# A change to a kernel

A Trainium2 kernel in raw Bass. Each change is traced through the code before it is run; then its result is given, and at the end why.

## The inputs

From the reference program:

~~~python
D_MODEL = 1024
BATCH = 1
SEQ = 2048
DEPTH = 1
HEAD_DIM = 64
RET_WIDTH = D_MODEL // 4
RET_HEADS = RET_WIDTH // HEAD_DIM
RET_CHUNK = 128
CONV_WIDTH = D_MODEL // 4
CONV_K = 3
NSA_WIDTH = D_MODEL // 2
NSA_HEADS = NSA_WIDTH // HEAD_DIM
NSA_KV_GROUPS = 2
NSA_HPG = NSA_HEADS // NSA_KV_GROUPS
NSA_KV_WIDTH = NSA_KV_GROUPS * HEAD_DIM
CMP_LEN = 32
CMP_STRIDE = 16
SLC_LEN = 64
SLC_TOPK = 8
SLC_QBLOCK = 32
WIN_LEN = 256
WIN_QBLOCK = 128
MIX_WIDTH = RET_WIDTH + CONV_WIDTH + NSA_WIDTH
D_FF = 4 * D_MODEL
XPOS_BASE = 10000.0
EPS = 1e-6
NEG_INF = -1e30
FORCE_BONUS = 1e4
IN_WIDTHS = (RET_WIDTH,) * 4 + (CONV_WIDTH,) * 3 + (NSA_WIDTH,) + (NSA_KV_WIDTH,) * 6 + (3 * NSA_HEADS,)
IN_WIDTH = sum(IN_WIDTHS)
kernel_name = 'hybrid_retnet_shortconv_nsa_block'
_drawn_inputs = setup_inputs
def setup_inputs(seed: int = 0) -> dict:
    key = jax.random.key(seed)
    ks = jax.random.split(key, 18)
    f32 = jnp.float32
    def nrm(k, shape, scale):
        return jax.random.normal(k, shape, f32) * scale
    return {
        'x': nrm(ks[0], (BATCH, SEQ, D_MODEL), 1.0),
        'norm_mix': 1.0 + nrm(ks[1], (DEPTH, D_MODEL), 0.05),
        'w_in': nrm(ks[2], (DEPTH, D_MODEL, IN_WIDTH), D_MODEL ** -0.5),
        'conv_w': nrm(ks[3], (DEPTH, CONV_K, CONV_WIDTH), CONV_K ** -0.5),
        'nsa_q_norm': 1.0 + nrm(ks[4], (DEPTH, HEAD_DIM), 0.05),
        'nsa_k_norm': 1.0 + nrm(ks[5], (DEPTH, HEAD_DIM), 0.05),
        'cmp_pe_k': nrm(ks[6], (DEPTH, CMP_LEN, HEAD_DIM), 0.1),
        'cmp_w1_k': nrm(ks[7], (DEPTH, CMP_LEN * HEAD_DIM, HEAD_DIM), (CMP_LEN * HEAD_DIM) ** -0.5),
        'cmp_w2_k': nrm(ks[8], (DEPTH, HEAD_DIM, HEAD_DIM), HEAD_DIM ** -0.5),
        'cmp_pe_v': nrm(ks[9], (DEPTH, CMP_LEN, HEAD_DIM), 0.1),
        'cmp_w1_v': nrm(ks[10], (DEPTH, CMP_LEN * HEAD_DIM, HEAD_DIM), (CMP_LEN * HEAD_DIM) ** -0.5),
        'cmp_w2_v': nrm(ks[11], (DEPTH, HEAD_DIM, HEAD_DIM), HEAD_DIM ** -0.5),
        'w_out': nrm(ks[12], (DEPTH, MIX_WIDTH, D_MODEL), MIX_WIDTH ** -0.5),
        'norm_mlp': 1.0 + nrm(ks[13], (DEPTH, D_MODEL), 0.05),
        'w_up': nrm(ks[14], (DEPTH, D_MODEL, D_FF), D_MODEL ** -0.5),
        'w_down': nrm(ks[15], (DEPTH, D_FF, D_MODEL), D_FF ** -0.5),
    }
def setup_inputs(seed=0):
    import zlib
    import numpy as np
    out = dict(_drawn_inputs(seed))
    spreads = {}
    factors = {'nsa_q_norm': 8.0, 'nsa_k_norm': 8.0, 'cmp_pe_k': 8.0, 'cmp_pe_v': 3.375}
    for name, (base, spread) in spreads.items():
        noise = np.random.default_rng([zlib.crc32(name.encode()), seed]).standard_normal(out[name].shape)
        drawn = base * np.exp(spread * noise) if base else spread * noise
        out[name] = jnp.asarray(drawn.astype(out[name].dtype))
    for name, factor in factors.items():
        out[name] = (out[name] * factor).astype(out[name].dtype)
    return out
~~~

## The kernel

This version passes the check below. Parts that the changes do not touch are left out, as marked.

~~~python
from contextlib import ExitStack
import numpy as np
import concourse.bass as bass
from concourse import mybir
ALU = mybir.AluOpType
ACT = mybir.ActivationFunctionType
F32 = mybir.dt.float32
F32R = mybir.dt.float32r
BF16 = mybir.dt.bfloat16
AX_X = mybir.AxisListType.X
P = 128
BANK = 512
EPS = 1e-6
class Space:
    def __init__(self, nc, stack, phase):
        self.nc, self.stack, self.phase = nc, stack, phase
    def sb(self, name, shape, dt=F32):
        return self.stack.enter_context(self.nc.sbuf_tensor(f"{self.phase}_{name}", shape, dt))
    def ps(self, name, shape, dt=F32):
        return self.stack.enter_context(self.nc.psum_tensor(f"{self.phase}_{name}", shape, dt))
    def sem(self, name):
# ... lines 22 to 28 stand in the diff
    HALVES = 2
    TT = S // P // HALVES
    NB = 9
# ... lines 32 to 38 left out
    with ExitStack() as stack:
        m = Space(nc, stack, "proj")
        ident = m.sb("ident", [P, P])
        gain = m.sb("gain", [P, D])
        neg_half = m.sb("neg_half", [P, 1])
# ... lines 44 to 52 stand in the diff
        w_hi = m.sb("w_hi", [P, RING, KT, BW], F32R)
# ... lines 54 to 69 left out
        w_lo_done = m.sem("w_lo_done")
# ... lines 71 to 76 stand in the diff
            return {1: (1, None), 3: (None, NB + 1), 4: (2, None)}.get(t, (None, None))
        @block.sync
        def _(sp):
# ... lines 80 to 90 left out
            sp.dma_start(ident[:, :], identity).then_inc(const_in, 16)
            sp.dma_start(gain[:, :], norm_mix.partition_broadcast(P)).then_inc(const_in, 16)
# ... lines 93 to 109 left out
        def _(act):
# ... lines 111 to 119 left out
            def square(n):
# ... lines 121 to 123 left out
                nc.scalar.activation(squares[:, n % 2, :], xt[:, n % XR, :], ACT.Square,
                                     accum_out=sum_sq[:, n % 2:n % 2 + 1]).then_inc(squared, 1)
            def high(n):
                act.wait_ge(transposed, n + 1)
                c = n % TT * P
                for g in range(GB):
# ... lines 130 to 140 stand in the diff
                for t in range(TT):
                    high(first + t)
# ... lines 143 to 148 left out
                if half == 1:
                    split_hi(NB + 2, 2, NB // RING)
# ... lines 151 to 158 stand in the diff
                                        ALU.subtract).then_inc(w_lo_done, 1)
            nc.gpsimd.memset(neg_half[:, :], -0.5).then_inc(const_set, 1)
            pool.wait_ge(const_set, 1)
            def root(n):
# ... lines 163 to 166 left out
                nc.gpsimd.tensor_scalar(mean_sq[:, b:b + 1], sum_sq[:, b:b + 1], 1.0 / D, EPS,
                                        ALU.mult, ALU.add).then_inc(mean_done, 1)
                pool.wait_ge(mean_done, n + 1)
                nc.gpsimd.tensor_tensor(rstd[:, b:b + 1], mean_sq[:, b:b + 1], neg_half[:, :],
                                        ALU.pow).then_inc(rstd_done, 1)
            for half in range(HALVES):
                first = half * TT
# ... lines 174 to 253 left out
            def transpose(n):
                pe.wait_ge(normed, n + 1)
                if n >= 2:
                    pe.wait_ge(lo_done, n - 1)
                for k in range(KT):
                    mm = nc.tensor.transpose(tp[n % 2 * GB + k // 4][:, k % 4 * P:k % 4 * P + P],
                                             xn[:, n % 2, k * P:(k + 1) * P], ident[:, :])
                mm.then_inc(transposed, 1)
# ... lines 262 to 285 left out
    def link(instruction):
        count[0] += 1
        instruction.then_inc(done, 1)
        eng.wait_ge(done, count[0])
    return link
MASKED = -1e30
HEAD = 64
RET_HEADS = 4
GROUPS = 2
HPG = 4
NSA_HEADS = GROUPS * HPG
STRIDE, CMP_LEN, SLC_LEN, TOPK = 16, 32, 64, 8
# ... lines 298 to 301 left out
NG = 3072
# ... lines 303 to 308 stand in the diff
class Constants:
# ... lines 310 to 316 stand in the diff
        self.decay = m.sb("decay", [P, RET_HEADS, P])
        self.row_decay = m.sb("row_decay", [P, 3, RET_HEADS])
# ... lines 319 to 321 left out
        self.kz = m.sb("kz", [P, RET_HEADS, P])
# ... lines 323 to 327 left out
CMP, SLC, WIN = 0, 1, 2
NBLKS = 32
VCOLS = {CMP: HEAD + NBLKS, WIN: VROWS, SLC: VROWS}
# ... lines 331 to 337 stand in the diff
def merge(a, b):
# ... lines 339 to 348 left out
class Plan:
    def __init__(self, tiles):
        units = tiles * GROUPS
        first = self.front(0) + self.select(0) + self.front(1) + self.selected_maxima(0)
# ... lines 353 to 386 left out
                self.values_n[s[1:]] = len(self.values_n)
# ... lines 388 to 395 stand in the diff
        assert sorted(p[1:] for p in order if p[0] == "*") == sorted(PIECES)
        assert [p for p in order if p[0] != "*"] == list(CMP_PIECES)
# ... lines 398 to 416 left out
    def front(self, u):
# ... lines 418 to 420 left out
        steps += [("scores", u, CMP, 0), ("row", u, WIN), ("values", u, CMP, 0), ("post", u, CMP),
                  ("scores", u, WIN, window[0])]
# ... lines 423 to 429 stand in the diff
    NW = (S - CMP_LEN) // STRIDE + 1
    KINDS = 2
    PAIRS = CMP_LEN // 2
# ... lines 433 to 446 stand in the diff
        kz, zk, v_s, v_w = consts.kz, consts.zk, consts.v_s, consts.v_w
        ka_s, ka_w = consts.ka_s, consts.ka_w
        neg_half = m.sb("neg_half", [P, 16])
# ... lines 450 to 456 stand in the diff
        qqT = m.sb("qqT", [P, RET_HEADS, P])
# ... lines 458 to 471 stand in the diff
        rstd = m.sb("rstd", [P, NSA_HEADS + 2 * GROUPS])
        qn = m.sb("qn", [P, NSA_HEADS, HEAD])
# ... lines 474 to 476 left out
        def last_slot(tensors):
            with ExitStack() as opening:
# ... lines 479 to 503 stand in the diff
        cmp_rstd = m.sb("cmp_rstd", [P, GROUPS])
        part_max = m.sb("part_max", [P, HPG, NT // 4])
# ... lines 506 to 519 stand in the diff
        front_ps = m.ps("front", [P, BANK])
        prep_ps = m.ps("prep", [P, BANK])
        turn_banks = score_ps + maxima_ps + selected_ps
        kc = weighted[:, 0:2, :]
# ... lines 524 to 530 stand in the diff
        conv_in = m.sem("conv_taps_in")
# ... lines 532 to 538 stand in the diff
        turn_read_dve = m.sem("turn_read_dve")
        bias_sum = m.sem("bias_sum")
        bias_set = m.sem("bias_set")
# ... lines 542 to 546 left out
        cmp_squares = m.sem("cmp_squares")
        cmp_powered = m.sem("cmp_powered")
# ... lines 549 to 552 left out
        tile_in = m.sems("tile_in", 2)
        mixed_stored = m.sems("mixed_stored", QR)
# ... lines 555 to 570 left out
        pool_mixed = m.sem("pool_mixed")
# ... lines 572 to 578 stand in the diff
        maxima_read = m.sem("maxima_read")
# ... lines 580 to 582 left out
        lift_done = {SLC: m.sem("lift_selected_done"), WIN: m.sem("lift_window_done")}
        turn_sum = {SLC: m.sem("turn_selected_sum"), WIN: m.sem("turn_window_sum")}
# ... lines 585 to 591 left out
        def tile_loaded(eng, i):
            eng.wait_ge(tile_in[i % 2], 16 * LOADS * (i // 2 + 1))
# ... lines 594 to 602 left out
        def _(sp):
            def load(i):
                b, rows = i % 2, slice(i * P, (i + 1) * P)
# ... lines 606 to 611 left out
                if i >= SR:
# ... lines 613 to 619 stand in the diff
                    cut = s if i == 0 else 0
# ... lines 621 to 633 stand in the diff
            load(1)
            for g in range(GROUPS):
                sp.dma_start(cmp_v[:, g, HEAD:], tables["overlap"]).then_inc(overlap_in, 16)
            load(2)
            for i in range(NT):
# ... lines 639 to 642 left out
                sp.dma_start(mixed_out[i * P:(i + 1) * P, :], mixed[:, i % QR, :]).then_inc(mixed_stored[i % QR], 16)
            for b in range(QR):
                sp.wait_ge(mixed_stored[b], 16 * len(range(b, NT, QR)))
        @block.gpsimd
        def _(pool):
# ... lines 648 to 653 left out
            nc.gpsimd.memset(selection[:, :], 0.0).then_inc(cleared, 1)
# ... lines 655 to 657 left out
            def mask(tensor, pattern, base, channel):
                link(nc.gpsimd.memset(tensor[:, :], 0.0))
                link(nc.gpsimd.affine_select(out=tensor[:, :], in_=tensor[:, :], compare_op=ALU.is_ge,
# ... lines 661 to 667 stand in the diff
                link(nc.gpsimd.affine_select(out=ident_bf[:, :], in_=ident_bf[:, :], compare_op=ALU.not_equal,
                                             fill=1.0, base=0, pattern=[[-1, P]], channel_multiplier=1))
# ... lines 670 to 673 left out
            def bc(ap, n):
                return ap.unsqueeze(2).to_broadcast([P, ap.shape[1], n])
            for i in range(NT):
                b, qr = i % 2, i % QR
# ... lines 678 to 708 left out
                link(nc.gpsimd.tensor_scalar(mean[:, :], ssq[:, :], 1.0 / HEAD, EPS, ALU.mult, ALU.add))
                nc.gpsimd.tensor_tensor(rstd[:, :], mean[:, :], neg_half[:, 0:NSA_HEADS + 2 * GROUPS],
# ... lines 711 to 716 stand in the diff
                    link(nc.gpsimd.tensor_tensor(taps[:, k, :], src[:, 0:CW], src[:, CW:], ALU.mult))
# ... lines 718 to 728 stand in the diff
                pool.wait_ge(o_ready, i + 1)
                nc.gpsimd.tensor_tensor(o_sq[:, :, :], o_ret[:, :, :], o_ret[:, :, :], ALU.mult).then_inc(o_squared, 1)
# ... lines 731 to 735 left out
                nc.gpsimd.tensor_tensor(mixed[:, qr, 0:RW], o_sq[:, :, :].rearrange("p h d -> p (h d)"),
# ... lines 737 to 754 stand in the diff
                    piece = step[2]
                    if piece.startswith("turn"):
# ... lines 757 to 764 left out
                    elif piece.startswith("first"):
                        j = int(piece[6:])
                        act.wait_ge(bias_set, 1)
                        act.wait_ge(first_sum, j + 1)
                        nc.scalar.activation(pre[:, j, 0:NW], front_ps[:, j * P:j * P + NW], ACT.Identity,
                                             bias=bias[:, j:j + 1]).then_inc(cmp_biased, 1)
# ... lines 771 to 832 left out
                elif kind == "weights":
                    act.wait_ge(cmp_max_ready, u + 1)
                    if u >= 1:
                        act.wait_ge(score_sum, plan.scores_n[u - 1, CMP, 0] + 1)
                        act.wait_ge(front_read, 2 * u - 1)
                    for h in range(HPG):
                        exp = nc.scalar.activation(cmp_weights[:, h, :], front_ps[:, h * P:(h + 1) * P], ACT.Exp,
                                                   bias=neg_max[:, CMP, h:h + 1], accum_out=cmp_sum[:, h:h + 1])
# ... lines 841 to 848 left out
                elif kind == "row":
                    branch = step[2]
                    n = plan.scores_n[u, branch, "row"]
                    qr, g = u // GROUPS % QR, u % GROUPS
# ... lines 853 to 859 stand in the diff
                    act.wait_ge(score_sum, n + 1)
                    if p >= PR:
                        act.wait_ge(probs_used, plan.values_n[plan.probs_by[p - PR]] + 1)
                    if step[2] == CMP:
                        ins = nc.scalar.copy(probs[:, p % PR, :], score_ps[n % 2][:, :])
                    else:
                        ins = nc.scalar.activation(probs[:, p % PR, :], score_ps[n % 2][:, :], ACT.Exp)
                    ins.then_inc(score_read, 1)
# ... lines 868 to 874 stand in the diff
            link(nc.vector.memset(ka_w[64:, :, :].bitcast(F32), 0.0))
            link(nc.vector.memset(ka_w[MAX_ROW:MAX_ROW + 1, :, :].bitcast(F32), 1.0))
            nc.vector.memset(ka_s[MAX_ROW:MAX_ROW + 1, :, :].bitcast(F32), 1.0).then_inc(blocks_set, 1)
            dve.wait_ge(cleared, 1)
# ... lines 879 to 897 stand in the diff
# ... lines 898 to 903 left out
                    elif piece == "silu":
                        dve.wait_ge(cmp_exp, KINDS)
# ... lines 906 to 909 left out
                    elif piece == "second":
# ... lines 911 to 914 left out
                        link(nc.vector.tensor_tensor(cmp_sq[0:NW, :, :], kc[0:NW, :, :], kc[0:NW, :, :], ALU.mult))
                        nc.vector.tensor_reduce(cmp_ssq[0:NW, :], cmp_sq[0:NW, :, :], AX_X, ALU.add)\
                            .then_inc(cmp_squares, 1)
                        link(nc.vector.tensor_copy(cmp_v[0:NW, :, 0:HEAD], out[:, 1, :, :]))
                        link(nc.vector.memset(qa_w[64:, QR - 1, :, :].bitcast(F32), 0.0))
                    elif piece == "normalise":
                        dve.wait_ge(cmp_powered, 1)
                        link(nc.vector.tensor_tensor(kc[0:NW, :, :], kc[0:NW, :, :],
                                                     cmp_rstd[0:NW, :].unsqueeze(2).to_broadcast([NW, GROUPS, HEAD]),
# ... lines 924 to 928 left out
                        nc.vector.tensor_copy(pack[0:NW, :, 0:HEAD], kc[0:NW, :, :]).then_inc(packed, 1)
                    elif piece == "pack":
                        dve.wait_ge(pack_turned, 1)
                        nc.vector.tensor_copy(cmp_k[:, :, :],
                                              score_ps[1][:, 0:GROUPS * P].rearrange("p (g n) -> p g n", g=GROUPS))\
                            .then_inc(keys_set, 1)
                        dve.wait_ge(keys_set, 1)
                elif kind == "prep":
                    i, piece = step[1:]
                    b, qr = i % 2, i % QR
                    if piece == "sums":
# ... lines 940 to 942 left out
# ... lines 943 to 951 stand in the diff
# ... lines 952 to 1021 left out
                elif kind == "selected":
                    qr, g = u // GROUPS % QR, u % GROUPS
                    dve.wait_ge(select_sum, u + 1)
                    nc.vector.tensor_copy(qa_s[64:64 + NBLK, qr, g * HPG:(g + 1) * HPG, :],
                                          front_ps[64:64 + NBLK, BANK - P:].unsqueeze(1)
                                          .to_broadcast([NBLK, HPG, P])).then_inc(rows_set, 1)
                elif kind == "post":
                    branch = step[2]
                    i, g = divmod(u, GROUPS)
                    qr = i % QR
# ... lines 1032 to 1037 left out
                    dst = mixed[:, qr, 2 * RW + g * HPG * HEAD:2 * RW + (g + 1) * HPG * HEAD]\
                        .rearrange("p (h d) -> p h d", h=HPG)
# ... lines 1040 to 1061 stand in the diff
                            dve.wait_ge(select_sum, u)
                        nc.vector.tensor_scalar(selection[:, 64:64 + NBLK], chosen[:, :], -1e38, MASKED,
                                                ALU.is_gt, ALU.mult).then_inc(sel_ready, 1)
# ... lines 1065 to 1074 stand in the diff
                        if branch == SLC:
                            add.then_inc(nsa_mixed, 1)
# ... lines 1077 to 1080 left out
        def _(pe):
            pe.wait_ge(cleared, 1)
            pe.wait_ge(ident_in, 16)
            for step in plan.steps:
                kind, u = step[0], step[1]
                i, g = divmod(u, GROUPS)
                qr = i % QR
# ... lines 1088 to 1099 stand in the diff
                        q = int(piece[5:])
# ... lines 1101 to 1110 left out
                    elif piece.startswith("first"):
                        j = int(piece[6:])
# ... lines 1113 to 1119 stand in the diff
                    elif piece == "second":
# ... lines 1121 to 1131 left out
                if kind == "prep":
# ... lines 1133 to 1137 left out
                    if name != FILLS[0]:
# ... lines 1139 to 1144 stand in the diff
                            mm = nc.tensor.transpose(prep_ps[:, h * P:(h + 1) * P], (qq if name == "qq" else kz)[:, h, :],
# ... lines 1146 to 1210 left out
                elif kind == "select":
                    pe.wait_ge(sel_ready, u + 1)
                    pe.wait_ge(front_read, 2 * u + 2)
                    nc.tensor.transpose(front_ps[:, BANK - P:], selection[:, :], ident[:, :]).then_inc(select_sum, 1)
                elif kind == "row":
                    branch = step[2]
# ... lines 1217 to 1225 stand in the diff
                    bank = score_ps[n % 2]
                    if n >= 2:
                        pe.wait_ge(score_read, n - 1)
                    if branch == CMP:
# ... lines 1230 to 1232 left out
                        mm.then_inc(score_sum, 1)
# ... lines 1234 to 1284 left out
def output_phase(nc, mixed, x, w_out, identity, x2):
    S, D = x.shape
# ... lines 1287 to 1293 left out
        ident = m.sb("ident", [P, P])
# ... lines 1295 to 1297 left out
        mt = m.sb("mixed", [P, 2, M])
# ... lines 1299 to 1413 left out
            def transpose(i, b):
                pe.wait_ge(mixed_in[b], i * 8 + 16)
                pe.wait_ge(lo_done, i + (b + 1))
                for k in range(KT):
                    mm = nc.tensor.transpose(tp[b * GB + k // 4][:, k % 4 * P:k % 4 * P + P],
                                             mt[:, b, k * P:(k + 1) * P], ident[:, :])
                mm.then_inc(transposed, 1)
# ... lines 1421 to 1449 left out
def mlp_phase(nc, x2, norm_mlp, w_up, w_down, identity, out):
    S, D = x2.shape
# ... lines 1452 to 1455 left out
    GROUPS = S // T
    FB = 2 * P
    FT = FB // P
    NB = FF // FB
    CB = D // BANK
    GB = D // BANK
    SUMS = TT * CB
# ... lines 1463 to 1465 left out
        ident = m.sb("ident", [P, P])
        gain = m.sb("gain", [P, D])
        neg_half = m.sb("neg_half", [P, 1])
        y = m.sb("y", [P, 2, TT, D])
        xn = m.sb("x_normed", [P, TT, D])
        squares = m.sb("squares", [P, TT, D], BF16)
        sum_sq = m.sb("sum_sq", [P, TT])
        mean_sq = m.sb("mean_sq", [P, TT])
        rstd = m.sb("rstd", [P, TT])
# ... lines 1475 to 1724 left out
            def transpose(g, t):
                pe.wait_ge(normed, g * TT + t + 1)
                if g * TT + t >= 1:
                    pe.wait_ge(lo_done, g * TT + t)
                for k in range(KT):
                    mm = nc.tensor.transpose(tp[k // 4][:, k % 4 * P:k % 4 * P + P],
                                             xn[:, t, k * P:(k + 1) * P], ident[:, :])
                mm.then_inc(transposed, 1)
# ... lines 1733 to 1763 left out
def shape_tables(S, D):
# ... lines 1765 to 1783 left out
    t_blk = (np.arange(S) // SLC_LEN)[:, None]
# ... lines 1785 to 1791 stand in the diff
def pair_rows(kinds):
    return np.ascontiguousarray(np.stack([pe.reshape(CMP_LEN // 2, P).T for pe in kinds], axis=1))
def build_layer(nc, a, out):
    _, S, D = a["x"].shape
    N = a["w_in"].shape[2]
    x = a["x"][0]
    z = nc.dram_tensor("z_scratch", (S, N), F32, kind="Internal").ap()
# ... lines 1799 to 1812 stand in the diff
    import concourse.bacc as bacc
# ... lines 1814 to 1825 left out
~~~

## The check

Each version is built for the chip and then run in the instruction-level simulator with its race detector on. The run must end, and the outputs must be finite and agree with the reference within bounds. A version can fail by a data race, a semaphore race, a deadlock, NaN or inf, wrong values, a read of memory that it has not written, or a refusal by the build. The simulator fills memory that was never written with NaN and refuses most reads of bytes that still belong to an earlier tile.

## Change 1, to the kernel above

~~~diff
--- before.py
+++ after.py
@@ -22,7 +22,7 @@
         return self.stack.enter_context(self.nc.semaphore(f"{self.phase}_{name}"))
     def sems(self, name, n):
         return [self.sem(f"{name}{i}") for i in range(n)]
-def projection_phase(nc, x, norm_mix, w_in, identity, z):
+def projection_phase(nc, x, norm_mix, w_in, identity, z, early, early_sources):
     S, D = x.shape
     N = w_in.shape[1]
     KT = D // P
@@ -44,9 +44,8 @@
         xt = m.sb("x_tile", [P, XR, D])
         xn = m.sb("x_normed", [P, 2, D])
         squares = m.sb("squares", [P, 2, D], BF16)
-        sum_sq = m.sb("sum_sq", [P, 2])
-        mean_sq = m.sb("mean_sq", [P, 2])
-        rstd = m.sb("rstd", [P, 2])
+        roots = m.sb("roots", [P, 6])
+        sum_sq, mean_sq, rstd = roots[:, 0:2], roots[:, 2:4], roots[:, 4:6]
         h_hi = m.sb("hT_hi", [P, KT, TT * P], F32R)
         h_lo = m.sb("hT_lo", [P, KT, TT * P], F32R)
         w_raw = m.sb("w_raw", [P, RING, KT, BW])
@@ -71,6 +70,8 @@
         product = m.sem("product")
         copied = m.sem("copied")
         z_free = m.sems("z_free", ZR)
+        early_cleared = m.sem("early_cleared")
+        early_in = m.sem("early_in")
         w_view = w_in.rearrange("(k p) n -> p k n", p=P)
         block = stack.enter_context(nc.Block())
         def split_after(t):
@@ -130,11 +131,23 @@
                     copy = nc.scalar.copy(h_hi[:, 4 * g:4 * g + 4, c:c + P],
                                           tp[n % 2 * GB + g][:, :].rearrange("p (k c) -> p k c", c=P))
                 copy.then_inc(hi_done, 1)
+            def load_early():
+                w1, w2, pairs = early
+                w1_rows, w2_rows, pair_rows = early_sources
+                act.wait_ge(early_cleared, 1)
+                act.dma_start(pairs[:, :, :], pair_rows).then_inc(early_in, 16)
+                for j in range(2):
+                    act.dma_start(w1[:, j, :, :], w1_rows[j].rearrange("(a p) e -> p a e", p=P)).then_inc(early_in, 16)
+                    for g in range(2):
+                        rows = slice(g * P // 2, (g + 1) * P // 2)
+                        act.dma_start(w2[rows, j, rows], w2_rows[j]).then_inc(early_in, 16)
             act.sem_inc(product, RING * TT)
             for n in range(XR):
                 load_x(n)
             for half in range(HALVES):
                 first = half * TT
+                if half == 1:
+                    load_early()
                 square(first)
                 square(first + 1)
                 split_hi(half * NB, 0, half * NB // RING)
@@ -151,8 +164,10 @@
                 with act.Fori(0, NB // RING - 1) as r:
                     for u in range(RING):
                         split_hi(r * RING + (half * NB + RING + u), u, r + (half * NB // RING + 1))
+            act.wait_ge(early_in, 16 * 7)
         @block.gpsimd
         def _(pool):
+            nc.gpsimd.memset(early[1][:, :, :], 0.0).then_inc(early_cleared, 1)
             def split_lo(n, u):
                 pool.wait_ge(w_hi_done, n + 1)
                 nc.gpsimd.tensor_tensor(w_lo[:, u, :, :], w_raw[:, u, :, :], w_hi[:, u, :, :].bitcast(F32),
@@ -303,6 +318,7 @@
 WIN_TILES = 256 // P + 1
 WR = WIN_TILES + 1
 QR = 3
+PR = 6
 MAX_ROW = 96
 VROWS = HEAD + 2
 BLOCK_ROWS = 64
@@ -310,7 +326,6 @@
     def __init__(self, m, S, conv_width):
         self.ident = m.sb("ident", [P, P])
         self.ident_bf = m.sb("ident_bf", [P, P], BF16)
-        self.ones = m.sb("ones", [P, P], F32R)
         self.cmp_mask = m.sb("cmp_mask", [P, S], BF16)
         self.causal = m.sb("causal", [P, P], BF16)
         self.beyond = m.sb("beyond", [P, P], BF16)
@@ -331,7 +346,7 @@
 PIECES = ("squares", "fill qq", "sums", "read qq", "gates", "fill kz", "normalise k", "read kz",
           "normalise q", "high", "low", "fill scores", "read scores", "fill output", "read output", "fill k", "read k",
           "fill q0", "read q0", "fill q1", "read q1", "output sums")
-CMP_PIECES = ("bias",) + tuple(f"turn {q}" for q in range(8)) + ("first 0", "first 1", "silu", "second", "normalise",
+CMP_PIECES = tuple(f"turn {q}" for q in range(8)) + ("bias", "first 0", "first 1", "silu", "second", "normalise",
                                                                   "pack")
 FILLS = [piece[5:] for piece in PIECES if piece.startswith("fill")]
 DVE_FILLS = ("scores", "output")
@@ -388,8 +403,8 @@
         self.probs_by = list(self.probs_n)
     @staticmethod
     def opening():
-        order = ("bias", "turn 0", "turn 1", "turn 2", "turn 3", "*squares", "turn 4", "turn 5", "*sums", "turn 6",
-                 "turn 7", "first 0", "*fill qq", "*read qq", "*normalise k", "*fill kz", "*read kz", "*normalise q",
+        order = ("turn 0", "turn 1", "turn 2", "turn 3", "*squares", "turn 4", "turn 5", "*sums", "turn 6",
+                 "turn 7", "bias", "first 0", "*fill qq", "*read qq", "*normalise k", "*fill kz", "*read kz", "*normalise q",
                  "*high", "first 1", "*low", "*gates", "*fill scores", "*read scores", "silu", "*fill output",
                  "*read output", "second", "*fill k", "*read k", "normalise", "*fill q0", "*read q0", "pack",
                  "*fill q1", "*read q1", "*output sums")
@@ -423,7 +438,7 @@
         for a, b in zip(window, window[1:]):
             steps += [("scores", u, WIN, b), ("values", u, WIN, a)]
         return steps + [("values", u, WIN, window[-1]), ("lift", u, WIN), ("turn", u, WIN), ("post", u, WIN)]
-def mixers_phase(nc, z, weights, conv_w, q_gain, k_gain, tables, consts, cmp_k, cmp_v, mixed_out):
+def mixers_phase(nc, z, early, conv_w, q_gain, k_gain, tables, consts, probs, cmp_k, cmp_v, mixed_out):
     S = z.shape[0]
     NT = S // P
     NBLK = S // SLC_LEN
@@ -433,14 +448,14 @@
     TURNS = KINDS * NT // 4
     assert NBLK == NBLKS and TURNS == 8
     plan = Plan(NT)
+    w1, w2, cmp_pe = early
     RW = RET_HEADS * HEAD
     CW = CC - CB_
-    PR = 5
     SR = 4
     LOADS = 5
     with ExitStack() as stack:
         m = Space(nc, stack, "mix")
-        ident, ident_bf, ones = consts.ident, consts.ident_bf, consts.ones
+        ident, ident_bf = consts.ident, consts.ident_bf
         cmp_mask, causal, beyond = consts.cmp_mask, consts.causal, consts.beyond
         decay, row_decay, conv_taps = consts.decay, consts.row_decay, consts.conv_taps
         q_gains, k_gains = consts.q_gains, consts.k_gains
@@ -450,7 +465,7 @@
         zt = m.sb("z", [P, 2, z.shape[1]])
         shifted = m.sb("shifted", [P, 2, 2, 2 * CW])
         rot = m.sb("rot", [P, 2, 2, HEAD])
-        sel_table = m.sb("sel_table", [P, SR, 3, NBLK])
+        sel_table = m.sb("sel_table", [P, SR, NBLK])
         r1 = m.sb("r1", [P, 8, HEAD])
         r2 = m.sb("r2", [P, 8, HEAD])
         qq = m.sb("qq", [P, RET_HEADS, P])
@@ -458,14 +473,11 @@
         kzT = m.sb("kzT", [P, RET_HEADS, P])
         ret_scores = m.sb("ret_scores", [P, RET_HEADS, P])
         state = m.sb("state", [P, RET_HEADS, HEAD])
-        o_ret = m.sb("o_ret", [P, RET_HEADS, HEAD])
-        o_sq = m.sb("o_sq", [P, RET_HEADS, HEAD])
         o_mean = m.sb("o_mean", [P, RET_HEADS])
         o_ssq = m.sb("o_ssq", [P, RET_HEADS])
         o_rstd = m.sb("o_rstd", [P, RET_HEADS])
         swish = m.sb("swish", [P, QR, RW])
         gates = m.sb("gates", [P, QR, 3 * NSA_HEADS])
-        taps = m.sb("taps", [P, 3, CW])
         sq = m.sb("sq", [P, NSA_HEADS + 2 * GROUPS, HEAD])
         ssq = m.sb("ssq", [P, NSA_HEADS + 2 * GROUPS])
         mean = m.sb("mean", [P, NSA_HEADS + 2 * GROUPS])
@@ -479,25 +491,26 @@
                 e = Space(nc, opening, "cmp")
                 e.sb("before_" + tensors[0][0], [P, QR - 1, NSA_HEADS, P])
                 return [e.sb(*t) for t in tensors]
-        w1 = last_slot([("w1_k", [P, PAIRS, HEAD])])
-        qb = m.sb("qb", [P, QR, NSA_HEADS, P], F32R)
-        w1 += last_slot([("w1_v", [P, PAIRS, HEAD])])
         qa_s = m.sb("qa_s", [P, QR, NSA_HEADS, P], F32R)
-        w2, pre, cmp_den, silu = last_slot([(name, [P, KINDS, P]) for name in ("w2", "pre", "den", "silu")])
+        pre, cmp_den, silu, pack = last_slot([("pre", [P, KINDS, P]), ("den", [P, KINDS, P]), ("silu", [P, KINDS, P]),
+                                              ("pack", [P, GROUPS, P])])
         qa_w = m.sb("qa_w", [P, QR, NSA_HEADS, P], F32R)
         with ExitStack() as opening:
             kv = Space(nc, opening, "cmp").sb("kv", [P, NT, KINDS * P])
         kb_s = m.sb("kb_s", [P, GROUPS, S], F32R)
         kb_w = m.sb("kb_w", [P, GROUPS, WR * P], F32R)
         with ExitStack() as opening:
-            kvT = Space(nc, opening, "cmp").sb("kvT", [P, KINDS, GROUPS, S])
+            e = Space(nc, opening, "cmp")
+            e.sb("before_qb", [P, NSA_HEADS, P])
+            kvT = e.sb("kvT", [P, KINDS, GROUPS, S])
+        qb = m.sb("qb", [P, QR, NSA_HEADS, P], F32R)
         mixed = m.sb("mixed", [P, QR, 2 * RW + NSA_HEADS * HEAD])
-        probs = m.sb("probs", [P, PR, HPG * P])
         lifted = {SLC: m.sb("lifted_selected", [P, HPG * P]), WIN: m.sb("lifted_window", [P, HPG * P])}
-        diag = {SLC: m.sb("diag_selected", [P, HPG, P], F32R), WIN: m.sb("diag_window", [P, HPG, P], F32R)}
         cmp_weights = m.sb("cmp_weights", [P, HPG, P])
-        pack = m.sb("cmp_pack", [P, GROUPS, P])
-        cmp_pe = m.sb("cmp_pe", [P, KINDS, PAIRS])
+        weighted = m.sb("weighted", [P, HPG, HEAD])
+        o_sq = m.sb("o_sq", [P, RET_HEADS, HEAD])
+        o_ret = m.sb("o_ret", [P, RET_HEADS, HEAD])
+        taps = m.sb("taps", [P, 3, CW])
         bias = m.sb("cmp_bias", [P, KINDS])
         cmp_ssq = m.sb("cmp_ssq", [P, GROUPS])
         cmp_mean = m.sb("cmp_mean", [P, GROUPS])
@@ -506,14 +519,13 @@
         top = m.sb("top", [P, 3, HPG])
         neg_max = m.sb("neg_max", [P, 3, HPG])
         cmp_sum = m.sb("cmp_sum", [P, HPG])
-        den = m.sb("den", [P, HPG])
-        weight = m.sb("weight", [P, HPG])
+        den = m.sb("den", [P, 2, HPG])
+        weight = m.sb("weight", [P, 2, HPG])
         importance = m.sb("importance", [P, HPG, NBLK])
         sel_score = m.sb("sel_score", [P, NBLK])
         best = m.sb("best", [P, TOPK])
         chosen = m.sb("chosen", [P, NBLK])
         selection = m.sb("selection", [P, P])
-        weighted = m.sb("weighted", [P, HPG, HEAD])
         score_ps = [m.ps(f"score{b}", [P, BANK]) for b in range(2)]
         maxima_ps = [m.ps(f"maxima{b}", [P, BANK]) for b in range(2)]
         selected_ps = [m.ps(f"selected{b}", [P, BANK]) for b in range(2)]
@@ -524,7 +536,6 @@
         cmp_sq = weighted[:, 2:4, :]
         kv_in = m.sems("kv_in", 4)
         ident_in = m.sem("ident_in")
-        w_in = m.sem("w_in")
         rows_in = m.sem("row_decay_in")
         decay_in = m.sem("decay_in")
         gains_in = m.sem("gains_in")
@@ -532,7 +543,6 @@
         blocks_set = m.sem("block_rows_set")
         overlap_in = m.sem("overlap_in")
         gain_scaled = m.sem("gain_scaled")
-        w2_cleared = m.sem("w2_cleared")
         masks_set = m.sem("masks_set")
         turned = m.sem("turned")
         turn_read_act = m.sem("turn_read_act")
@@ -572,7 +582,7 @@
         compressed_sum = m.sem("compressed_sum")
         cmp_max_ready = m.sem("cmp_max_ready")
         cmp_weighted = m.sem("cmp_weighted")
-        diag_ready = {SLC: m.sem("diag_selected_ready"), WIN: m.sem("diag_window_ready")}
+        max_ready = {SLC: m.sem("max_selected_ready"), WIN: m.sem("max_window_ready")}
         score_sum = m.sem("score_sum")
         score_read = m.sem("score_read")
         maxima_sum = m.sem("maxima_sum")
@@ -613,7 +623,7 @@
                     sp.wait_ge(sel_ready, GROUPS * (i - SR + 1))
                 sp.dma_start(zt[:, b, :], z[rows, :]).then_inc(tile_in[b], 16)
                 if i == 0:
-                    for s in range(1, 4):
+                    for s in range(2, 4):
                         load_kv(s)
                     sp.wait_ge(cleared, 1)
                 for s in (1, 2):
@@ -621,13 +631,14 @@
                     sp.dma_start(shifted[cut:, b, s - 1, :], z[i * P - s + cut:(i + 1) * P - s, CC:CC + 2 * CW])\
                         .then_inc(tile_in[b], 16)
                 sp.dma_start(rot[:, b, :, :], tables["rotation"][rows, :, :]).then_inc(tile_in[b], 16)
-                sp.dma_start(sel_table[:, i % SR, :, :], tables["selection"][rows, :, :]).then_inc(tile_in[b], 16)
+                sp.dma_start(sel_table[:, i % SR, :], tables["selection"][rows, :]).then_inc(tile_in[b], 16)
             def load_kv(s):
                 sp.dma_start(kv[:, 4 * s:4 * s + 4, :],
                              z[4 * s * P:(4 * s + 4) * P, NKC:NKC + KINDS * P].rearrange("(t p) c -> p t c", p=P))\
                     .then_inc(kv_in[s], 16)
             sp.dma_start(ident[:, :], tables["identity"]).then_inc(ident_in, 16)
             load_kv(0)
+            load_kv(1)
             load(0)
             for k in range(3):
                 sp.dma_start(conv_taps[:, k, :], conv_w[k].partition_broadcast(P)).then_inc(conv_in, 16)
@@ -661,7 +672,6 @@
                                              fill=MASKED, base=base, pattern=pattern,
                                              channel_multiplier=channel))
             def masks():
-                link(nc.gpsimd.memset(ones[:, :].bitcast(F32), 1.0))
                 mask(causal, [[1, P]], 0, -1)
                 mask(beyond, [[-1, P]], -1, 1)
                 link(nc.gpsimd.memset(ident_bf[:, :], 0.0))
@@ -711,6 +721,10 @@
                                         ALU.pow).then_inc(rstd_ready, 1)
                 if i == 0:
                     masks()
+                    pool.wait_ge(cmp_squares, 1)
+                    link(nc.gpsimd.tensor_scalar(cmp_mean[:, :], cmp_ssq[:, :], 1.0 / HEAD, EPS, ALU.mult, ALU.add))
+                    nc.gpsimd.tensor_tensor(cmp_rstd[:, :], cmp_mean[:, :], neg_half[:, 0:GROUPS],
+                                            ALU.pow).then_inc(cmp_powered, 1)
                     pool.wait_ge(conv_in, 48)
                 for k in range(3):
                     src = zt[:, b, CC:CC + 2 * CW] if k == 2 else shifted[:, b, 1 - k, :]
@@ -718,11 +732,6 @@
                 link(nc.gpsimd.tensor_tensor(taps[:, :, :], taps[:, :, :], conv_taps[:, :, :], ALU.mult))
                 link(nc.gpsimd.tensor_tensor(taps[:, 0, :], taps[:, 0, :], taps[:, 1, :], ALU.add))
                 link(nc.gpsimd.tensor_tensor(taps[:, 0, :], taps[:, 0, :], taps[:, 2, :], ALU.add))
-                if i == 0:
-                    pool.wait_ge(cmp_squares, 1)
-                    link(nc.gpsimd.tensor_scalar(cmp_mean[:, :], cmp_ssq[:, :], 1.0 / HEAD, EPS, ALU.mult, ALU.add))
-                    nc.gpsimd.tensor_tensor(cmp_rstd[:, :], cmp_mean[:, :], neg_half[:, 0:GROUPS],
-                                            ALU.pow).then_inc(cmp_powered, 1)
                 if i >= QR:
                     pool.wait_ge(mixed_stored[qr], 16 * (i // QR))
                 link(nc.gpsimd.tensor_tensor(mixed[:, qr, RW:RW + CW], taps[:, 0, :], zt[:, b, CB_:CB_ + CW], ALU.mult))
@@ -737,18 +746,10 @@
                                         swish[:, qr, :], ALU.mult).then_inc(pool_mixed, 1)
         @block.scalar
         def _(act):
-            act.dma_start(cmp_pe[:, :, :], tables["pe_pairs"]).then_inc(w_in, 16)
-            for j, (w1_, w2_) in enumerate(weights):
-                act.dma_start(w1[j][:, :, :], w1_.rearrange("(a p) e -> p a e", p=P)).then_inc(w_in, 16)
             act.dma_start(row_decay[:, :, :], tables["row_decay"]).then_inc(rows_in, 16)
             act.dma_start(q_gains[:, :], q_gain.partition_broadcast(P)).then_inc(gains_in, 16)
             act.dma_start(k_gains[:, :], k_gain.partition_broadcast(P)).then_inc(gains_in, 16)
             act.dma_start(decay[:, :, :], tables["decay"]).then_inc(decay_in, 16)
-            act.wait_ge(w2_cleared, 1)
-            for j, (w1_, w2_) in enumerate(weights):
-                for g in range(GROUPS):
-                    rows = slice(g * HEAD, (g + 1) * HEAD)
-                    act.dma_start(w2[rows, j, rows], w2_).then_inc(w_in, 16)
             for step in plan.steps:
                 kind, u = step[0], step[1]
                 if kind == "cmp":
@@ -853,7 +854,7 @@
                     q = qa_s if branch == SLC else qa_w
                     act.wait_ge(score_sum, n + 1)
                     nc.scalar.copy(q[MAX_ROW:MAX_ROW + 1, qr, g * HPG:(g + 1) * HPG, :],
-                                   score_ps[n % 2][MAX_ROW:MAX_ROW + 1, :].rearrange("p (h c) -> p h c", h=HPG))\
+                                   score_ps[n % 2][0:1, :].rearrange("p (h c) -> p h c", h=HPG))\
                         .then_inc(score_read, 1)
                 elif kind == "scores":
                     n, p = plan.scores_n[step[1:]], plan.probs_n[step[1:]]
@@ -868,7 +869,6 @@
         @block.vector
         def _(dve):
             link = chain(dve, dve_done)
-            nc.vector.memset(w2[:, :, :], 0.0).then_inc(w2_cleared, 1)
             nc.vector.memset(pack[:, :, :], 0.0)
             nc.vector.memset(cmp_v[:, :, 0:HEAD], 0.0)
             link(nc.vector.memset(qa_w[64:, 0:QR - 1, :, :].bitcast(F32), 0.0))
@@ -879,19 +879,17 @@
             def bc(ap, n):
                 return ap.unsqueeze(2).to_broadcast([P, ap.shape[1], n])
             def maxima_done(u, branch):
-                link(nc.vector.tensor_scalar(neg_max[:, branch, :], top[:, branch, :], MASKED / 10, -1.0,
-                                             ALU.max, ALU.mult))
                 if u >= 1:
                     dve.wait_ge(score_sum, plan.scores_n[u - 1, branch, "row"] + 1)
-                nc.vector.tensor_tensor(diag[branch][:, :, :], ident[:, :].unsqueeze(1).to_broadcast([P, HPG, P]),
-                                        bc(neg_max[:, branch, :], P), ALU.mult).then_inc(diag_ready[branch], 1)
+                nc.vector.tensor_scalar(neg_max[:, branch, :], top[:, branch, :], MASKED / 10, -1.0,
+                                        ALU.max, ALU.mult).then_inc(max_ready[branch], 1)
             for step in plan.steps:
                 kind, u = step[0], step[1]
                 if kind == "cmp":
                     piece = step[2]
                     if piece == "bias":
                         dve.wait_ge(bias_sum, 1)
-                        nc.vector.tensor_copy(bias[:, :], front_ps[:, BANK - KINDS:]).then_inc(bias_set, 1)
+                        nc.vector.tensor_copy(bias[:, :], prep_ps[:, BANK - KINDS:]).then_inc(bias_set, 1)
                     elif piece.startswith("turn"):
                         q = int(piece[5:])
                         j, t0 = divmod(4 * q, NT)
@@ -943,9 +941,9 @@
                         nc.vector.tensor_reduce(ssq[:, :], sq[:, :, :], AX_X, ALU.add).then_inc(ssq_ready, 1)
                     elif piece == "gates":
                         dve.wait_ge(exps_ready, i + 1)
-                        for t in (swish, gates):
-                            link(nc.vector.tensor_scalar(t[:, qr, :], t[:, qr, :], 1.0, None, ALU.add))
-                            link(nc.vector.reciprocal(t[:, qr, :], t[:, qr, :]))
+                        nc.vector.tensor_scalar(gates[:, qr, :], gates[:, qr, :], 1.0, None, ALU.add)
+                        link(nc.vector.tensor_scalar(swish[:, qr, :], swish[:, qr, :], 1.0, None, ALU.add))
+                        link(nc.vector.reciprocal(swish[:, qr, :], swish[:, qr, :]))
                         nc.vector.tensor_tensor(swish[:, qr, :], swish[:, qr, :], zt[:, b, RG:RG + RW],
                                                 ALU.mult).then_inc(gates_ready, 1)
                     elif piece == "normalise k":
@@ -1040,22 +1038,22 @@
                     gate = gates[:, qr, :].rearrange("p (h c) -> p h c", c=3)[:, g * HPG:(g + 1) * HPG, branch]
                     if branch == CMP:
                         dve.wait_ge(cmp_weighted, u + 1)
-                        link(nc.vector.tensor_scalar(den[:, :], cmp_sum[:, :], 1e-30, None, ALU.max))
-                        link(nc.vector.reciprocal(den[:, :], den[:, :]))
+                        nc.vector.scalar_tensor_tensor(out=den[:, 1, :], in0=cmp_sum[:, :], scalar=1e-30, in1=gate,
+                                                       op0=ALU.max, op1=ALU.mult)
+                        link(nc.vector.tensor_scalar(den[:, 0, :], cmp_sum[:, :], 1e-30, None, ALU.max))
+                        link(nc.vector.reciprocal(weight[:, :, :], den[:, :, :]))
                         link(nc.vector.tensor_tensor(importance[:, :, :], out[:, :, HEAD:],
-                                                     bc(den[:, :], NBLK), ALU.mult))
-                        link(nc.vector.tensor_tensor(weight[:, :], den[:, :], gate, ALU.mult))
+                                                     bc(weight[:, 0, :], NBLK), ALU.mult))
                         if i >= QR and g == 0:
                             dve.wait_ge(mixed_stored[qr], 16 * (i // QR))
-                        nc.vector.tensor_tensor(dst, out[:, :, 0:HEAD], bc(weight[:, :], HEAD), ALU.mult)\
+                        nc.vector.tensor_tensor(dst, out[:, :, 0:HEAD], bc(weight[:, 1, :], HEAD), ALU.mult)\
                             .then_inc(front_read, 1)
                         dve.wait_ge(front_read, 2 * u + 1)
                         link(nc.vector.tensor_reduce(sel_score[:, :],
                                                      importance[:, :, :].rearrange("p h j -> p j h"),
                                                      AX_X, ALU.add))
-                        for t, op in ((0, ALU.add), (1, ALU.mult), (2, ALU.add)):
-                            link(nc.vector.tensor_tensor(sel_score[:, :], sel_score[:, :],
-                                                         sel_table[:, i % SR, t, :], op))
+                        link(nc.vector.tensor_tensor(sel_score[:, :], sel_score[:, :], sel_table[:, i % SR, :],
+                                                     ALU.add))
                         link(nc.vector.max(best[:, :], sel_score[:, :]))
                         link(nc.vector.match_replace(chosen[:, :], best[:, :], sel_score[:, :], -3e38))
                         if u >= 1:
@@ -1065,10 +1063,10 @@
                         dve.wait_ge(sel_ready, u + 1)
                     else:
                         read, count = (selected_read, u + 1) if branch == SLC else (front_read, 2 * u + 2)
-                        link(nc.vector.tensor_scalar(den[:, :], out[:, :, HEAD], 1e-30, None, ALU.max))
-                        link(nc.vector.reciprocal(den[:, :], den[:, :]))
-                        link(nc.vector.tensor_tensor(weight[:, :], den[:, :], gate, ALU.mult))
-                        nc.vector.tensor_tensor(weighted[:, :, :], out[:, :, 0:HEAD], bc(weight[:, :], HEAD),
+                        link(nc.vector.scalar_tensor_tensor(out=den[:, 1, :], in0=out[:, :, HEAD], scalar=1e-30,
+                                                            in1=gate, op0=ALU.max, op1=ALU.mult))
+                        link(nc.vector.reciprocal(weight[:, 1, :], den[:, 1, :]))
+                        nc.vector.tensor_tensor(weighted[:, :, :], out[:, :, 0:HEAD], bc(weight[:, 1, :], HEAD),
                                                 ALU.mult).then_inc(read, 1)
                         dve.wait_ge(read, count)
                         add = nc.vector.tensor_tensor(dst, dst, weighted[:, :, :], ALU.add)
@@ -1088,12 +1086,11 @@
                 if kind == "cmp":
                     piece = step[2]
                     if piece == "bias":
-                        pe.wait_ge(w_in, 16 * 7)
                         for j in range(KINDS):
                             at = BANK - KINDS + j
                             for h in range(GROUPS):
                                 for l in range(PAIRS):
-                                    mm = nc.tensor.matmul(front_ps[h * HEAD:(h + 1) * HEAD, at:at + 1], w1[j][:, l, :],
+                                    mm = nc.tensor.matmul(prep_ps[h * HEAD:(h + 1) * HEAD, at:at + 1], w1[:, j, l, :],
                                                           cmp_pe[:, j, l:l + 1], start=l == 0, stop=l == PAIRS - 1)
                         mm.then_inc(bias_sum, 1)
                     elif piece.startswith("turn"):
@@ -1113,7 +1110,7 @@
                         for h in range(GROUPS):
                             pe.wait_ge((turn_read_act, turn_read_dve)[h], (j + 1) * TURNS // KINDS)
                             for l in range(PAIRS):
-                                mm = nc.tensor.matmul(front_ps[h * HEAD:(h + 1) * HEAD, j * P:j * P + NW], w1[j][:, l, :],
+                                mm = nc.tensor.matmul(front_ps[h * HEAD:(h + 1) * HEAD, j * P:j * P + NW], w1[:, j, l, :],
                                                       kvT[:, j, h, 2 * l:2 * l + (NW - 1) * STRIDE + 1:STRIDE],
                                                       start=l == 0, stop=l == PAIRS - 1)
                         mm.then_inc(first_sum, 1)
@@ -1139,6 +1136,8 @@
                         prep_read(pe, i, FILLS[FILLS.index(name) - 1])
                     elif i >= 1:
                         prep_read(pe, i - 1, FILLS[-1])
+                    else:
+                        pe.wait_ge(bias_set, 1)
                     if name in ("qq", "kz"):
                         pe.wait_ge(rot_ready, i + 1)
                         for h in range(RET_HEADS):
@@ -1217,9 +1216,11 @@
                     n = plan.scores_n[u, branch, "row"]
                     if n >= 2:
                         pe.wait_ge(score_read, n - 1)
-                    pe.wait_ge(diag_ready[branch], u + 1)
-                    nc.tensor.matmul(score_ps[n % 2][:, :], ones[:, :], diag[branch][:, :, :],
-                                     start=True, stop=True).then_inc(score_sum, 1)
+                    pe.wait_ge(max_ready[branch], u + 1)
+                    for h in range(HPG):
+                        mm = nc.tensor.transpose(score_ps[n % 2][0:1, h * P:(h + 1) * P],
+                                                 neg_max[:, branch, h:h + 1], ident[:, :])
+                    mm.then_inc(score_sum, 1)
                 elif kind == "scores":
                     branch, j = step[2:]
                     n = plan.scores_n[u, branch, j]
@@ -1785,7 +1786,7 @@
     j = np.arange(blocks)[None, :]
     forced = (j == 0) | (j == t_blk) | (j == t_blk - 1)
     eligible = (j <= t_blk).astype(f)
-    selection = np.stack([1e4 * forced, eligible, eligible - 1], axis=1)
+    selection = 1e4 * forced + (eligible - 1)
     tables = {"identity": np.eye(P), "rotation": rotation, "decay": decay, "row_decay": row_decay,
               "overlap": overlap, "selection": selection}
     return {name: np.ascontiguousarray(t, dtype=f) for name, t in tables.items()}
@@ -1799,14 +1800,19 @@
     mixed = nc.dram_tensor("mixed_scratch", (S, a["w_out"].shape[1]), F32, kind="Internal").ap()
     x2 = nc.dram_tensor("x2_scratch", (S, D), F32, kind="Internal").ap()
     ident = a["identity"]
-    projection_phase(nc, x, a["norm_mix"][0], a["w_in"][0], ident, z)
+    with ExitStack() as stack:
+        e = Space(nc, stack, "cmp")
+        early = (e.sb("w1", [P, 2, CMP_LEN // 2, HEAD]), e.sb("w2", [P, 2, P]), e.sb("pe_pairs", [P, 2, CMP_LEN // 2]))
+        projection_phase(nc, x, a["norm_mix"][0], a["w_in"][0], ident, z, early,
+                         ((a["cmp_w1_k"][0], a["cmp_w1_v"][0]), (a["cmp_w2_k"][0], a["cmp_w2_v"][0]), a["pe_pairs"]))
     with ExitStack() as stack:
         m = Space(nc, stack, "keys")
+        probs = m.sb("probs", [P, PR, HPG * P])
         cmp_k = m.sb("cmp_k", [P, GROUPS, P])
         cmp_v = m.sb("cmp_v", [P, GROUPS, HEAD + S // SLC_LEN])
         consts = Constants(m, S, CC - CB_)
-        mixers_phase(nc, z, [(a["cmp_w1_k"][0], a["cmp_w2_k"][0]), (a["cmp_w1_v"][0], a["cmp_w2_v"][0])],
-                     a["conv_w"][0], a["nsa_q_norm"][0], a["nsa_k_norm"][0], a, consts, cmp_k, cmp_v, mixed)
+        mixers_phase(nc, z, early, a["conv_w"][0], a["nsa_q_norm"][0], a["nsa_k_norm"][0], a, consts, probs, cmp_k, cmp_v,
+                     mixed)
     output_phase(nc, mixed, x, a["w_out"][0], ident, x2)
     mlp_phase(nc, x2, a["norm_mlp"][0], a["w_up"][0], a["w_down"][0], ident, out[0])
 def kernel(**inputs):
~~~

### Trace

1. Hunks, in order.
- `projection_phase` gains `early`: `w1` [128,2,16,64], `w2` [128,2,128] and `pe_pairs` [128,2,16], with sems `early_cleared` and `early_in`. `sum_sq`, `mean_sq` and `rstd` become slices of `roots`.
- `PR` becomes 6, `ones` is removed, and "bias" moves after "turn 7".
- `sel_table` loses its dimension of 3. `w1_k`, `w1_v` and `w2` leave the mixers' slots, and `pack` enters the last slot of `qa_w`.
- `kvT` and `qb` move. `weighted`, `o_sq`, `o_ret` and `taps` are placed after `cmp_weights`. `den` and `weight` double, and `diag` goes.
- `load_kv(1)` comes earlier, the Pool block on `cmp_squares` moves up, and the ACT loads go.
- The maxima row becomes transposes into partition 0. Bias goes to `prep_ps`.
- Gates lose their reciprocal, which `post` folds in. The selection table is pre-summed.
- `probs` moves into "keys".

2. Early loads. The increments are one for `pairs` and, per `j`, one for `w1` and two for `w2`: 1+2·3 = 7, and `act.wait_ge(early_in, 16 * 7)` waits for exactly that total. Only the full total is used, so partial counts from several DMAs in flight do no harm, the hazard the Trainium skill's DMA page describes. The memset of `w2` is Pool's first instruction and its `early_cleared` precedes the diagonal loads; both diagonal blocks are 64×64, so the rest stays zero.

3. Do the early bytes survive into the mixers? Their sizes are 8192+1024+128 = 9344 B per partition. After the stack closes, "keys" opens with `probs`, 6·2048 = 12288 B, which covers them; `cmp_k` starts beyond. `probs` is written by ACT only after `act.wait_ge(score_sum, n + 1)`, an increment by a PE score matmul. PE reads `w1` in "bias", "first 0" and "first 1", and `w2` in "second". Scores need `cmp_k`, made at "pack", and PE matmuls finish in order. The plan's assembly is partly left out, but the opening steps produce what the scores consume. Closed by `score_sum`.

4. `kvT` overlay, in bytes from the start of `qb`. `kvT` occupies 4096 to 36864. `qb` is 0–12288, `mixed` to 24576, the two `lifted` to 28672, `cmp_weights` to 30720, `weighted` to 31744, `o_sq` to 32768, `o_ret` to 33792, `taps` to 36864. Slot 0 of `qb`, needed by tile 0, lies outside. Which of the others could be written before "first 1" ends? `taps`: Pool now waits `cmp_squares` first, raised by DVE in "second", after `silu`, which waits `cmp_exp` for both kinds, after `first_sum`. `mixed` and `o_sq` follow on Pool. `o_ret` is produced by "*read output", placed after "silu" on DVE. `weighted` is first used as `kc` in "second". `qb` slots 1 and 2 belong to later tiles. Every overlap is ordered.

5. Can the earlier Pool wait deadlock? Pool has already issued its rotations and `rstd` for tile 0, plus `masks()`. What it holds back are only the taps, which nothing up to "second" consumes in printed lines; `mixed` already followed this wait. No cycle.

6. `pack` now shares `qa_w` slot 2: `pre`, `den`, `silu` and `pack` are 1024 B each, 4096 in all, exactly the slot. "second" runs `memset(qa_w[64:, QR - 1, :, :])`; then "normalise" writes `pack[0:NW, :, 0:HEAD]`. Does the memset harm `pack`? It writes zeros where zeros already stood, before the data. Does `pack` harm `qa_w`? Partitions 64–126 of heads 6 and 7, columns 0–63, keep compressed keys when tile 2 uses the slot, going by the printed write. Row 96 is overwritten by the row copy, and rows 0–63 by the queries. The other rows meet `ka_w[64:]`, memset to 0.0 with only `MAX_ROW` set to 1.0. Finite times zero adds nothing, and `kc` is finite. PE's transpose of `pack` is over before, by `pack_turned`. The WIN matmul lines are left out; on the printed rows this is harmless, though it leans on the zeros of `ka_w`.

7. Bias in `prep_ps`: columns 510–511. "fill qq" overwrites the whole bank, but for `i == 0` the first fill has `pe.wait_ge(bias_set, 1)`. DVE copies out before that increment. The opening lists "bias" after "turn 7" and "first 0" next, equal to `CMP_PIECES`, so both asserts hold.

8. Row. The transpose of `neg_max[:, branch, h:h+1]` ([128,1]) with `ident` gives [1,128] at `score_ps[n % 2][0:1, ...]`; four fill 512 columns, all fp32. Old result: ones times a diagonal, the same `neg_max` per column. PE waited for `ident_in` at its start. ACT reads partition 0 and writes partition 96, both quadrant starts; the Trainium skill does not forbid different starts for input and output. WAR on `neg_max`: DVE now waits for `score_sum` of the previous row before rewriting it, and that wait moved ahead of the write.

9. Gates and weights. `gates` holds 1+e, so `weight[:,1] = 1/(max(sum,1e-30)·(1+e))`, the old product. `importance` uses `weight[:,0]`, without the gate. `den[:,1]` is unlinked, but a linked op on the same engine, with its wait, stands between it and the reciprocal. `in0` in PSUM and `gate` in SBUF make one PSUM tensor input. `cmp_sum` is rewritten only after `front_read` 2u-1, raised after both reads. `weight` is reused after waits on `read` or `front_read`.

10. Selection. Old: (s+1e4·forced)·eligible+eligible−1. Eligible columns are equal, and every forced block is at or before `t_blk`. An ineligible column gives s−1 against −1; causally masked compressed blocks contribute s=0 there. Same ranking. The table is [S,32] and the DMA slice matches; `LOADS` stays 5.

11. Space. The mixers lose `ones`, `diag` and part of `sel_table`. The early tensors add 9344 B to the projection; its ring constants are left out, so the total cannot be formed.

12. Weighing. Nothing found is certain to fail. The riskiest access is the reuse of `kvT` bytes by `taps`, closed by `pool.wait_ge(cmp_squares, 1)`; next is `pack` left in `qa_w`, neutralised by zero rows of `ka_w`. A residual doubt is the projection's space. The forecast is that the version passes.

Verdict before the run: it passes the check (chance of passing: 78 in 100).

### Result

The version read memory that it had not written, or went out of bounds.

~~~text
RuntimeError: Attempt to read data for sbuf tensor mix_qa_w (id: 72) accessed memory that's potentially conflicting with
  - cmp_pack (line 18, 
~~~

## Trying a fix

The message refuses a read of `mix_qa_w` (id 72) because bytes in it conflict with `cmp_pack`; line 18, given for `cmp_pack`, is the allocation in `Space.sb`, and the message is cut after it. Change 1 listed `pack` in the `last_slot` call, so it fills heads 6 and 7 of `qa_w` slot 2. DVE clears `qa_w[64:, QR - 1, :, :]` in "second", but "normalise" then writes `pack[0:NW, :, 0:HEAD]`, putting partitions 64 to 126 back under `pack`. Step 6 saw these leftovers and called them harmless by value; ownership decides instead. A repair must clear the slot after the last read of `pack`. Behind `pack_turned` that holds, and `pack` keeps its shared place; clearing it earlier also zeroes bytes under `pack` before its transpose.

~~~diff
--- before.py
+++ after.py
@@ -915,5 +915,4 @@
                             .then_inc(cmp_squares, 1)
                         link(nc.vector.tensor_copy(cmp_v[0:NW, :, 0:HEAD], out[:, 1, :, :]))
-                        link(nc.vector.memset(qa_w[64:, QR - 1, :, :].bitcast(F32), 0.0))
                     elif piece == "normalise":
                         dve.wait_ge(cmp_powered, 1)
@@ -928,4 +927,5 @@
                     elif piece == "pack":
                         dve.wait_ge(pack_turned, 1)
+                        link(nc.vector.memset(qa_w[64:, QR - 1, :, :].bitcast(F32), 0.0))
                         nc.vector.tensor_copy(cmp_k[:, :, :],
                                               score_ps[1][:, 0:GROUPS * P].rearrange("p (g n) -> p g n", g=GROUPS))\
~~~

After `pack_turned`, PE has read `pack` and, earlier in its order, `silu`; the other users of the slot are finished too. The linked memset then gives rows 64 to 127 to `qa_w`, long before tile 2 uses slot 2, and rows 0 to 63 likely come whole from the queries. The number of links is unchanged, and no space is added. The remaining risk is a second fault in the enlarged overlays of `kvT` or `probs`, which the early stop could have hidden. Chance of passing: 85 in 100.

The patched version passed the check.

The run confirms that the late memset ends the refused read; the patched version was not run on a chip. It cures the fault: stale rows are now really zeroed. `cmp_k`'s copy now waits for that memset. "A repair must clear the slot after the last read of `pack`" is too strong: a separate buffer for `pack` would also do, giving up the sharing. That queries fill rows 0 to 63 rested on left-out lines, as did PE's reads of `pack` and `silu` before `pack_turned`.

## Why change 1 failed

The rule is in the check's text: most reads of bytes that still belong to an earlier tile are refused, whatever they hold. Before the change `pack` had its own buffer, `m.sb("cmp_pack", ...)`, so the memset in "second" had no later write of `pack` to undo it. The refused read is likely the WIN score matmul of tile 2.

On a chip the leftover keys are finite, and the printed memsets of `ka_w` put zeros in its rows from 64 up, `MAX_ROW` apart, so the products would be zero. This suggests only the checker objects; the WIN matmul lines are left out, and no chip run shows it.

The trace in hindsight. Step 6 went wrong. It found some of the very bytes, writing that "Partitions 64–126 of heads 6 and 7, columns 0–63, keep compressed keys when tile 2 uses the slot", then rested on "Finite times zero adds nothing". That argument concerns values; step 6 never tested ownership, though it quoted both writes in their order.

Step 6 also asked whether the memset harms `pack`. That answer holds for the values: `pack` was zeroed at the start and its data came later. Ownership was not tested here either: the memset left partition 127 of `pack` under `qa_w` before PE's transpose, whose lines are left out, and the late memset ends that overlap as well.

Step 12 repeated the error, calling `pack` "neutralised by zero rows of `ka_w`". The run of the patched version showed no second fault.

To carry over. When a change moves a scratch tile into bytes that another tile uses later, check that every byte read under the later name is written under that name after the scratch tile's last write and last read. Zero operands in the matmul do not excuse the read in this simulator.
